# A change to a kernel

A Trainium2 kernel in Tile. Each change is traced through the code before it is run; then its result is given, and at the end why.

## The inputs

From the reference program:

~~~python
D_MODEL = 1024
BATCH = 1
SEQ = 256
DEPTH = 2
GRID_W = 64
CTX_LEN = 256
N_EVEN = (DEPTH + 1) // 2
N_ODD = DEPTH // 2
EPS = 1e-6
A_CH = D_MODEL // 2
CONV_K = 31
B_CH = D_MODEL // 2
B_HEADS = 8
B_HD = B_CH // B_HEADS
CHUNK = 128
IN_E = 2 * A_CH + 2 * B_CH
QK_NOPE = 128
QK_ROPE = 64
V_HD = 128
MLA_HEADS = D_MODEL // V_HD
Q_RANK = 384
KV_RANK = 256
IN_O = Q_RANK + KV_RANK + QK_ROPE
ROPE_AXIS = QK_ROPE // 2
ROPE_FREQS = ROPE_AXIS // 2
ROPE_BASE = 10000.0
Q_BLOCK = 128
ATTN_SCALE = (QK_NOPE + QK_ROPE) ** -0.5
D_FF = 2816
N_EXPERTS = 8
TOP_K = 2
D_EXPERT = 3584
kernel_name = 'hybrid_conv_gmlp_mla_moe_dit'
_drawn_inputs = setup_inputs
def setup_inputs(seed: int = 0) -> dict:
    key = jax.random.key(seed)
    ks = iter(jax.random.split(key, 64))
    def nrm(shape, s=1.0):
        return jax.random.normal(next(ks), shape, jnp.float32) * s
    def gain(shape):
        return 1.0 + nrm(shape, 0.02)
    D = D_MODEL
    return {
        'x': nrm((BATCH, SEQ, D)),
        'c': nrm((BATCH, D)),
        'ctx': nrm((BATCH, CTX_LEN, D)),
        'c_ctx': nrm((D,)),
        'w_ada': nrm((DEPTH, D, 6 * D), 0.5 * D ** -0.5),
        'b_ada': nrm((DEPTH, 6 * D), 0.02),
        'norm_g': gain((DEPTH, 2, D)),
        'e_w_in': nrm((N_EVEN, D, IN_E), D ** -0.5),
        'e_conv_w': nrm((N_EVEN, CONV_K, A_CH), CONV_K ** -0.5),
        'e_conv_b': nrm((N_EVEN, A_CH), 0.02),
        'e_ln_a_g': gain((N_EVEN, A_CH)),
        'e_ln_a_b': nrm((N_EVEN, A_CH), 0.02),
        'e_ln_v_g': gain((N_EVEN, B_CH)),
        'e_ln_v_b': nrm((N_EVEN, B_CH), 0.02),
        'e_w_s': nrm((N_EVEN, B_HEADS, CHUNK, CHUNK), CHUNK ** -0.5),
        'e_b_s': gain((N_EVEN, B_HEADS, CHUNK)),
        'e_w_out': nrm((N_EVEN, A_CH + B_CH, D), (A_CH + B_CH) ** -0.5),
        'e_ffn_w1': nrm((N_EVEN, D, D_FF), D ** -0.5),
        'e_ffn_w3': nrm((N_EVEN, D, D_FF), D ** -0.5),
        'e_ffn_w2': nrm((N_EVEN, D_FF, D), D_FF ** -0.5),
        'o_w_in': nrm((N_ODD, D, IN_O), D ** -0.5),
        'o_g_q': gain((N_ODD, Q_RANK)),
        'o_g_kv': gain((N_ODD, KV_RANK)),
        'o_w_uq': nrm((N_ODD, Q_RANK, MLA_HEADS * (QK_NOPE + QK_ROPE)), Q_RANK ** -0.5),
        'o_w_ukv': nrm((N_ODD, KV_RANK, MLA_HEADS * (QK_NOPE + V_HD)), KV_RANK ** -0.5),
        'o_w_o': nrm((N_ODD, MLA_HEADS * V_HD, D), (MLA_HEADS * V_HD) ** -0.5),
        'o_router': nrm((N_ODD, D, N_EXPERTS), D ** -0.5),
        'o_exp_w1': nrm((N_ODD, N_EXPERTS, D, D_EXPERT), D ** -0.5),
        'o_exp_w3': nrm((N_ODD, N_EXPERTS, D, D_EXPERT), D ** -0.5),
        'o_exp_w2': nrm((N_ODD, N_EXPERTS, D_EXPERT, D), D_EXPERT ** -0.5),
        'final_g': gain((D,)),
    }
def setup_inputs(seed=0):
    import zlib
    import numpy as np
    out = dict(_drawn_inputs(seed))
    spreads = {}
    factors = {'ctx': 2.992,
     'norm_g': 3.029,
     'e_conv_b': 8.0,
     'e_ln_a_g': 22.596,
     'e_ln_a_b': 25.029,
     'e_ln_v_g': 8.0,
     'e_ln_v_b': 8.0,
     'e_b_s': 8.0,
     'o_g_q': 8.0,
     'o_g_kv': 8.0,
     'final_g': 19.71}
    for name, (base, spread) in spreads.items():
        noise = np.random.default_rng([zlib.crc32(name.encode()), seed]).standard_normal(out[name].shape)
        drawn = base * np.exp(spread * noise) if base else spread * noise
        out[name] = __import__('jax').numpy.asarray(drawn.astype(out[name].dtype))
    for name, factor in factors.items():
        out[name] = (out[name] * factor).astype(out[name].dtype)
    return out
~~~

## The kernel

This version passes the check below. Parts that the changes do not touch are left out, as marked.

~~~python
from contextlib import ExitStack
import numpy as np
import concourse.bacc as bacc
import concourse.bass as bass
import concourse.tile as tile
from concourse import mybir
from concourse.bass_utils import run_bass_kernel_spmd
from concourse._compat import with_exitstack
F32 = mybir.dt.float32
F32R = mybir.dt.float32r
I32 = mybir.dt.int32
AF = mybir.ActivationFunctionType
ALU = mybir.AluOpType
AX = mybir.AxisListType
PSUM = bass.MemoryType.PSUM
P = 128
D = 1024
KD = D // P
TX = 256
# ... lines 20 to 26 stand in the diff
FF_CUT = (0, 8, 15, 22)
HEADS = 8
ATTN_SCALE = 192 ** -0.5
N_EXP = 8
LATE = 8
ROOM = 2048
ROOMS = 8
MORE = 5
D_EXP = 3584
N_J = D_EXP // 512
CAP = P
_PRM = {}
_at = 0
for _n, _w in (("cc", 16), ("ng", 64), ("bada", 192), ("cw", 4 * CONV_K), ("cb", 4), ("lag", 4), ("lab", 4),
               ("gq", 3), ("gkv", 2), ("fg", 8), ("rt", 64)):
    _PRM[_n] = (_at, _w)
# ... lines 43 to 46 left out
for _n, _w in (("ident", 128), ("tri", 128), ("iota", 128), ("lt", 64)):
# ... lines 48 to 52 left out
for _n, _w in (("cos", 256), ("sin", 256), ("both", 256), ("fold", 128), ("swap", 128), ("first", 1)):
# ... lines 54 to 56 left out
class Stream:
    def __init__(self, nc, pool, specs, loads_ahead, splits_ahead):
        self.nc, self.pool = nc, pool
        self.specs = specs
        self.loads_ahead, self.splits_ahead = loads_ahead, splits_ahead
        self.raws = {}
        self.order = []
        for s in specs:
            if s[1] not in self.order:
                self.order.append(s[1])
        self.pos = {k: i for i, k in enumerate(self.order)}
        self.last = {}
        for i, s in enumerate(specs):
            self.last[s[1]] = i
        self.src = {s[1]: s[2] for s in specs}
        self.at = {s[0]: i for i, s in enumerate(specs)}
# ... lines 73 to 91 stand in the diff
                self.nc.sync.dma_start(raw[:, c], src[:, c])
            self.raws[key] = raw
            self.loaded += 1
    def split_to(self, n):
        while self.split < min(n, len(self.specs)):
            name, key, _, off, size, exact = self.specs[self.split]
            self.load_to(self.pos[key] + 1)
            raw = self.raws[key][:, off : off + size]
            if exact:
                self.done[name] = raw
            else:
                if name in self.lent:
                    wh, wl = self.lent.pop(name)
                else:
                    wh = self.pool.tile([P, 1024], F32R, tag="wh", name=f"wh{self.split}")
                    wl = self.pool.tile([P, 1024], F32R, tag="wl", name=f"wl{self.split}")
                self.nc.scalar.copy(wh[:, :size], raw)
                self.nc.vector.tensor_sub(wl[:, :size], raw, wh[:, :size].bitcast(F32))
                self.done[name] = (wh, wl)
            if self.last[key] == self.split:
                del self.raws[key]
            self.split += 1
    def get(self, name):
        i = self.at[name]
        self.load_to(self.pos[self.specs[i][1]] + 1 + self.loads_ahead)
        self.split_to(i + 1 + self.splits_ahead)
        return self.done.pop(name)
def weight_order(w):
    specs = []
    def chunk(key, src, parts, exact=False):
        at, n = 0, 0
        while parts:
            piece, size = [], 0
            while parts and size + parts[0][1] <= ROOM:
                piece.append((parts[0][0], size, parts[0][1]))
                size += parts.pop(0)[1]
            for name, off, cols in piece:
                specs.append((name, (key, n), src[:, at : at + size], off, cols, exact))
            at, n = at + size, n + 1
    def ada(l, *cs):
        for c in cs:
            chunk(("ada", l, c), w["ada"][l, c], [(f"ada{l}_{c}_{h}", 2048) for h in range(2)], True)
    ada(0, 0)
    chunk(("win", 0), w["win"][0], [(f"win0{m}", 1024) for m in range(4)])
    ada(0, 1, 2, 3)
    chunk(("win", 1), w["win"][1], [(f"win1{m}", 1024) for m in range(4)])
    ada(0, 4, 5)
# ... lines 139 to 147 stand in the diff
        n = len(specs)
        chunk(("ffn", i), w["f13"][i], [(f"f{h}_{2 * i + f}", 1024) for f in range(2) for h in (1, 3)])
        ffn[2 * i], ffn[2 * i + 1] = specs[n : n + 2], specs[n + 2 : n + 4]
        del specs[n:]
    specs += ffn.pop(0) + ffn.pop(1)
    for t in range(3):
        for f in range(FF_CUT[t], FF_CUT[t + 1]):
            specs += ffn.pop(f, [])
        nk = FF_CUT[t + 1] - FF_CUT[t]
        for g in range(2):
            chunk(("f2", t, g), w[f"f2{t}"][g], [(f"f2_{t}_{4 * g + m}", nk * P) for m in range(4)])
    chunk("owin_kv", w["owkv"], [(f"owkv{m}", 1024) for m in range(3)])
    ada(1, 3, 4, 5)
    chunk("owin_q", w["owq"], [(f"owq{m}", 1024) for m in range(3)])
    ada(1, 6, 7)
    late = []
    for p in range(4):
        chunk(("pair", p), w["opair"][p], [(f"qr{p}", 384), (f"k{p}", 512), (f"qn{p}", 768), (f"v{p}", 512)])
        if p:
            late.append(specs.pop())
            specs += late[p - 2 : p - 1]
            ada(1, 7 + p)
    specs.append(late[2])
    for g in range(2):
        chunk(("wo", g), w["wo"][g], [(f"wo{4 * g + m}", 1024) for m in range(4)])
    ada(1, 11)
    steps = [(e, j) for e in range(N_EXP) for j in range(N_J)]
    def second(e, j):
        chunk(("e2", e, j), w["e2"][e, j], [(f"e2_{e}_{j}_{f}", 1024) for f in range(4)])
    for i, (e, j) in enumerate(steps):
# ... lines 178 to 182 left out
        for h in range(2):
            chunk(("e13", e, j, h), w["e13"][e, j, h], [(f"e13_{e}_{j}_{4 * h + k}", 1024) for k in range(4)])
        if i and not end:
            second(*steps[i - 1])
    specs += held
    second(*steps[-1])
    return specs
@with_exitstack
def trunk(ctx: ExitStack, tc, w, out, taps=None):
    nc = tc.nc
    taps = taps or {}
    const = ctx.enter_context(tc.tile_pool(name="const", bufs=1))
    wp = ctx.enter_context(tc.tile_pool(name="wp", bufs=4))
    ps = ctx.enter_context(tc.tile_pool(name="ps", bufs=1, space=PSUM))
    tmp = ctx.enter_context(tc.tile_pool(name="tmp", bufs=6))
    small = ctx.enter_context(tc.tile_pool(name="small", bufs=2))
    n_mm = [0]
    def bank(kind="mm"):
        if kind == "mm":
            i = n_mm[0] % 6
            n_mm[0] += 1
            kind = "A" if i < 4 else "B"
        bufs = {"A": 4, "B": 2, "C": 2}[kind]
        return ps.tile([P, 512], F32, tag=kind, bufs=bufs, name=f"bank{kind}")
    def scratch(dtype=F32):
        return tmp.tile([P, T], dtype, tag="tmp", name="scratch")
    def mm3(acc, wh, wl, ah, al, first, last):
        nc.tensor.matmul(acc, wh, ah, start=first, stop=False)
        nc.tensor.matmul(acc, wh, al, start=False, stop=False)
        nc.tensor.matmul(acc, wl, ah, start=False, stop=last)
    def hilo(hi, lo, src):
        nc.scalar.copy(hi, src)
        nc.vector.tensor_sub(lo, src, hi.bitcast(F32))
    def tap(name, ap):
        if name in taps:
            nc.sync.dma_start(taps[name], ap)
    prm = const.tile([P, N_PRM], F32, name="prm")
    nc.sync.dma_start(prm, w["prm"])
    right = ExitStack()
    xp = right.enter_context(tc.tile_pool(name="xp", bufs=1, side="right"))
# ... lines 223 to 229 stand in the diff
    def prm_(n):
        return prm[:, _PRM[n][0] : _PRM[n][0] + _PRM[n][1]]
    def cst_(n):
        return cst[:, _CST[n][0] : _CST[n][0] + _CST[n][1]]
    ident = cst_("ident")
    eps = const.tile([P, 1], F32, name="eps")
    nc.vector.memset(eps, EPS)
    ones = const.tile([P, P], F32, name="ones")
# ... lines 238 to 266 stand in the diff
        return l, c, acc, rows
    def ada_finish(l, c, acc, rows):
        for b in range(4):
            nc.tensor.transpose(acc[:, b * P : (b + 1) * P], rows[:, b * P : (b + 1) * P], ident)
        parts = acc.rearrange("p (b q r) -> p b r q", b=4, q=4)[:, :, :2, :]
        nc.vector.tensor_reduce(out=adaT[:, l, c], in_=parts, axis=AX.X, op=ALU.add)
        nc.vector.tensor_add(adaT[:, l, c], adaT[:, l, c], bada[:, l, c])
        s, c6 = c // 6, c % 6
        if c6 < 4:
            k = slice(2 * c6, 2 * c6 + 2)
            nc.vector.scalar_tensor_tensor(out=gsc[:, l, s, k, :], in0=adaT[:, l, c, 2:4, :], scalar=1.0,
                                           in1=ng[:, l, s, k, :], op0=ALU.add, op1=ALU.mult)
    def ada(l, *chunks):
        last = None
        for c in chunks:
            now = ada_sums(l, c)
            if last:
                ada_finish(*last)
            last = now
        ada_finish(*last)
# ... lines 287 to 289 left out
    class Sum:
        def __init__(self, n):
            self.n, self.acc, self.last = n, None, None
        def square(self, ap):
            if self.acc is None:
                self.acc = small.tile([P, T], F32, tag="sum", name="sum", bufs=2)[:, : self.n]
                nc.scalar.activation(self.acc, ap, AF.Square)
            else:
                if self.last is not None:
                    nc.vector.tensor_add(self.acc, self.acc, self.last)
                self.last = scratch()[:, : self.n]
                nc.scalar.activation(self.last, ap, AF.Square)
        def roots(self, count, then=None):
            nt = self.n // P
            t = bank("C")
            for j, part in enumerate((self.acc, self.last)):
                for i in range(nt):
                    nc.tensor.matmul(t[:, i : i + 1], part[:, i * P : (i + 1) * P], ones[:, 0:1],
                                     start=(i == 0 and j == 0), stop=(i == nt - 1 and j == 1))
            r = small.tile([P, 8], F32, tag="root", name="root")
            nc.scalar.activation(r[:, :nt], t[:, :nt], AF.Sqrt, bias=eps, scale=1.0 / count)
            if then:
                ready_for(then, r)
            nc.vector.reciprocal(r[:, 4 : 4 + nt], r[:, :nt])
            return r[:, 4 : 4 + nt]
        def rstd(self, count, then=None, between=None):
            r = self.roots(count, then)
            if between:
                between()
            out = bank()[:, : self.n]
            for i in range(self.n // P):
                nc.tensor.matmul(out[:, i * P : (i + 1) * P], r[:, i : i + 1].to_broadcast([P, P]), ident,
                                 start=True, stop=True)
            return out
    def outer(names, hi, lo, n_tok=T):
        accs = [bank() for _ in names]
        parts = [ws.get(nm) for nm in names]
        cut = KD - 3
        for k in range(cut):
            for acc, (wh, wl) in zip(accs, parts):
                mm3(acc[:, :n_tok], wh[:, k * P : (k + 1) * P], wl[:, k * P : (k + 1) * P], hi(k), lo(k), k == 0, False)
        for m, (acc, (wh, wl)) in enumerate(zip(accs, parts)):
            for k in range(cut, KD):
                mm3(acc[:, :n_tok], wh[:, k * P : (k + 1) * P], wl[:, k * P : (k + 1) * P], hi(k), lo(k), False, k == KD - 1)
            yield m, acc
    def one(name, hi, lo, n_tok, nk=KD):
        acc = bank()
        wh, wl = ws.get(name)
        for k in range(nk):
# ... lines 339 to 350 stand in the diff
            nc.vector.scalar_tensor_tensor(out=lo[:, c], in0=n[:, c], scalar=shift(l, s, k, r), in1=hi[:, c].bitcast(F32),
                                           op0=ALU.add, op1=ALU.subtract)
    def residual(k, acc, s):
        for r in range(2):
# ... lines 355 to 367 stand in the diff
        return [hq.tile([P, 4, T], F32R, tag="hq", name="hq") for _ in range(4)]
    def operand():
        h = quads()
        return (lambda k: h[k // 4][:, k % 4, :]), (lambda k: h[2 + k // 4][:, k % 4, :])
# ... lines 372 to 377 stand in the diff
        tap_l = mix.tile([P, CONV_K], F32R, name="tap_l")
        half = CONV_K // 2
# ... lines 380 to 386 stand in the diff
        nc.gpsimd.memset(mean_w, 1.0 / 512)
        taps_left = []
        def pair(ap):
            return ap.rearrange("p (r t) -> p r t", r=2)
        def tap_step(m, j):
            o, i = pair(cv[:, m, :]), pad[:, m, :, j : j + TX]
            if j == (PE_TAPS if m == 3 else 0):
                nc.vector.tensor_scalar(out=o, in0=i, scalar1=cw[:, m, j : j + 1], scalar2=prm_("cb")[:, m : m + 1],
                                        op0=ALU.mult, op1=ALU.add)
            else:
                nc.vector.scalar_tensor_tensor(out=o, in0=i, scalar=cw[:, m, j : j + 1], in1=o,
                                               op0=ALU.mult, op1=ALU.add)
        def glu(m, val, gate):
            sg = scratch()
            nc.scalar.activation(sg, gate, AF.Sigmoid)
            nc.vector.tensor_mul(pad[:, m, :, half : half + TX], pair(val), pair(sg))
# ... lines 403 to 420 stand in the diff
        got = {}
        accs = [bank() for _ in range(4)]
        parts = []
# ... lines 424 to 443 stand in the diff
            got[m] = one(f"win1{m}", hi, lo, T)
            if m == 0:
                nc.sync.dma_start(ws_t, w["ws"])
                nc.sync.dma_start(bc, w["bc"])
                nc.sync.dma_start(cst[:, P:], w["cst"][:, P:])
# ... lines 449 to 454 stand in the diff
            wh, wl = ws.get(f"winv{q}")
            for kk in range(2):
                k = 2 * q + kk
                c = slice(kk * 512, (kk + 1) * 512)
                for t in range(4):
                    tk = slice(t * P, (t + 1) * P)
                    nc.tensor.matmul(vacc[t], hi(k)[:, tk], wh[:, c], start=(k == 0), stop=False)
# ... lines 462 to 491 stand in the diff
            for t in range(4):
                for hd in (2 * m, 2 * m + 1):
                    o = 64 * (hd % 2)
                    nc.tensor.matmul(sacc[o : o + 64, t * P : (t + 1) * P], vs[t][:, hd * 64 : (hd + 1) * 64],
                                     ws_t[:, hd, :], start=True, stop=True, tile_position=(0, o))
            s = scratch()
            bb = bc[:, 2, m * P : (m + 1) * P].unsqueeze(1).to_broadcast([P, 4, P])
# ... lines 499 to 512 stand in the diff
                nc.vector.tensor_add(cv[:, 3, :], cv[:, 3, :], acc3)
            nc.tensor.matmul(mean, mean_w, cv[:, m, :], start=(m == 0), stop=(m == 3))
        var = Sum(T)
# ... lines 516 to 541 stand in the diff
    hi, lo = operand()
    modulated(0, rstd, 0, 1, hi(0), lo(0))
    ada_finish(*due[0])
    due.append(ada_sums(1, 2))
    modulated(1, rstd, 0, 1, hi(1), lo(1))
    ada_finish(*due[1])
    for k in range(2, KD):
        modulated(k, rstd, 0, 1, hi(k), lo(k))
    ada_finish(*due[2])
    with tc.tile_pool(name="ffn", bufs=1, side="right", reuse_waits="tile") as fp:
        gh = fp.tile([P, 8, T], F32R, name="gh")
        gl = fp.tile([P, 8, T], F32R, name="gl")
        def act(i, a1, a3):
            s = scratch()
            nc.scalar.activation(s, a1, AF.Silu)
            g = scratch()
            nc.vector.tensor_mul(g, s, a3)
            hilo(gh[:, i, :], gl[:, i, :], g)
            return s
        st = Sum(T)
        for t in range(3):
            f0, f1 = FF_CUT[t], FF_CUT[t + 1]
            f = f0
            if t == 0:
                got = []
                for m, acc in outer(["f1_0", "f3_0", "f1_1", "f3_1"], hi, lo):
                    got.append(acc)
# ... lines 569 to 583 left out
    due = [ada_sums(1, 3)]
    rstd = st.rstd(D, None, lambda: due.append(ada_sums(1, 4, "mm")))
    hi, lo = operand()
# ... lines 587 to 596 left out
    lp = right.enter_context(tc.tile_pool(name="lp", bufs=1, side="right", reuse_waits="tile"))
# ... lines 598 to 607 left out
    with tc.tile_pool(name="latent", bufs=1, side="left", reuse_waits="tile") as lt:
# ... lines 609 to 611 left out
        for m, acc in outer([f"owkv{m}" for m in range(3)], hi, lo):
# ... lines 613 to 634 left out
        due = [ada_sums(1, 6)]
# ... lines 636 to 644 left out
    op = left.enter_context(tc.tile_pool(name="heads", bufs=1, side="left", reuse_waits="tile"))
    att = ExitStack()
    late = att.enter_context(tc.tile_pool(name="late", bufs=2, side="left", reuse_waits="tile"))
    ap = att.enter_context(tc.tile_pool(name="att", bufs=2, side="left", reuse_waits="tile"))
    o_h = op.tile([P, HEADS, TX], F32R, name="o_h")
    o_l = op.tile([P, HEADS, TX], F32R, name="o_l")
    def project(p):
        wh, wl = ws.get(f"qr{p}")
        turn = bank()
# ... lines 654 to 658 left out
        wh, wl = ws.get(f"k{p}")
# ... lines 660 to 676 left out
        wh, wl = ws.get(f"qn{p}")
        acc = bank()
# ... lines 679 to 712 left out
    def values(p):
        wh, wl = ws.get(f"v{p}")
# ... lines 715 to 729 left out
    def attend(p, probs, v_h, v_l):
        for b in range(2):
            pt_h = late.tile([P, 4, TX], F32R, tag="pt_h", name="pt_h")
            pt_l = late.tile([P, 4, TX], F32R, tag="pt_l", name="pt_l")
            for qt in range(2):
                tp = bank("C")
                for t in range(4):
                    nc.tensor.transpose(tp[:, t * P : (t + 1) * P], probs[2 * b + qt][:, t * P : (t + 1) * P], ident)
                c = slice(qt * P, (qt + 1) * P)
                hilo(pt_h[:, :, c], pt_l[:, :, c], tp.rearrange("p (t q) -> p t q", t=4))
            if b == 0 and p < 3:
                extra = ada_sums(1, 8 + p, "mm")
            acc = bank()[:, :TX]
            hd = slice(b * P, (b + 1) * P)
            for t in range(4):
                mm3(acc, v_h[:, t, hd], v_l[:, t, hd], pt_h[:, t, :], pt_l[:, t, :], t == 0, t == 3)
            hilo(o_h[:, 2 * p + b, :], o_l[:, 2 * p + b, :], acc)
        if p < 3:
            ada_finish(*extra)
# ... lines 749 to 755 left out
        if p:
            v = values(p)
        o = attend(p, probs, *v)
    att.close()
# ... lines 760 to 769 stand in the diff
    acc = bank("C")
    for k in range(KD):
        nc.tensor.matmul(acc[:N_EXP, :1], rt[:, k, :], shift(1, 1, k, 0), start=(k == 0), stop=(k == KD - 1))
    col = rp.tile([N_EXP, 1], F32, name="col")
    nc.vector.tensor_copy(col, acc[:N_EXP, :1])
    nc.tensor.matmul(acc[:, :N_EXP], col.to_broadcast([N_EXP, P]), ident[:N_EXP, :N_EXP], start=True, stop=True)
# ... lines 776 to 780 left out
    raw_lg = bank("C")
    st = Sum(TX)
    ready_for(AF.Sqrt, o)
    def logits(k):
        for t in range(2):
            nc.tensor.matmul(raw_lg[:, t * 8 : t * 8 + 8], x1[:, k, t * P : (t + 1) * P], rtg[:, k, :],
                             start=(k == 0 and t == 0), stop=(k == KD - 1 and t == 1))
# ... lines 788 to 794 stand in the diff
        nc.scalar.activation(xg[:, m, :], x1[:, m, :], AF.Copy, scale=gain(1, 1, m, 0))
        if 0 < m <= 7:
            logits(m - 1)
    tap("att", x1)
    left.close()
    mo = left.enter_context(tc.tile_pool(name="moe", bufs=1, side="left", reuse_waits="tile"))
    tok_h = mo.tile([P, 2, D], F32R, name="tok_h")
    tok_l = mo.tile([P, 2, D], F32R, name="tok_l")
# ... lines 803 to 808 left out
    turned_x = [[bank() for _ in range(2)] for _ in range(2)]
    def turn_x(k):
        for t in range(2):
            nc.tensor.transpose(turned_x[t][k // 4][:, k % 4 * P : (k % 4 + 1) * P], xg[:, k, t * P : (t + 1) * P], ident)
    in_order = ExitStack()
    in_order.enter_context(tc.manual_schedule(engines={mybir.EngineType.PE, mybir.EngineType.Activation, mybir.EngineType.DVE}))
    for k in range(0, 4):
        turn_x(k)
    r = st.roots(D)
    for k in range(7, 8):
        logits(k)
    for t in range(2):
        nc.vector.scalar_tensor_tensor(out=lg[:, t, :], in0=raw_lg[:, t * 8 : t * 8 + 8], scalar=r[:, t : t + 1], in1=base,
                                       op0=ALU.mult, op1=ALU.add)
# ... lines 823 to 863 left out
            r = small.tile([P, 8], F32, tag="root", name="root")
# ... lines 865 to 883 left out
        acc = bank("C")
# ... lines 885 to 894 left out
    with tc.tile_pool(name="exp", bufs=2, side="right", reuse_waits="tile") as ep:
# ... lines 896 to 899 left out
            return ep.tile([P, 2, D], F32R, tag="xe", name="xe", bufs=2) if n_slots[0] % 3 else third()
        def hots(p):
            G = ep.tile([P, 2, 2, CAP], F32R, tag="G", name="G", bufs=1)
# ... lines 903 to 906 left out
        def gather(p):
            xe = [slots().rearrange("p h (k s) -> p h k s", k=KD) for _ in range(2)]
# ... lines 909 to 920 left out
        def spread(p):
            G, tp = Gs.pop(p), bank("C")
# ... lines 923 to 939 left out
        ws.splits_ahead = 3
# ... lines 941 to 960 left out
        def up(e, j):
            xe = xes[e]
            a1, a3 = ps.tile([P, 512], F32, tag="A", bufs=4, name="a1"), ps.tile([P, 512], F32, tag="A", bufs=4, name="a3")
            for k in range(KD):
                wh, wl = ws.get(f"e13_{e}_{j}_{k}")
# ... lines 966 to 978 left out
        def turn(g, last=False):
            tp = bank("C")
# ... lines 981 to 990 left out
        def down(e, j, t_h, t_l, fs=range(4)):
            if j == 0:
                ys[e] = [ps.tile([P, 512], F32, tag="B", bufs=2, name="yb") for _ in range(2)]
            yb = ys[e]
            for f in fs:
                wh, wl = ws.get(f"e2_{e}_{j}_{f}")
                first, last = j == 0 and f == 0, j == N_J - 1 and f == 3
# ... lines 998 to 1081 left out
        def overflow():
            G = ep.tile([P, 2, 2, CAP], F32R, tag="G", name="G", bufs=1)[:, 0].bitcast(F32)
# ... lines 1084 to 1086 left out
            xe, y = room[:, 0, :].rearrange("p (k s) -> p k s", k=KD), room[:, 1, :]
            def places(e, first):
                tp = bank("C")
# ... lines 1090 to 1098 left out
            for e in range(N_EXP):
# ... lines 1100 to 1112 left out
                for j in range(N_J):
                    a1, a3 = bank("A"), bank("A")
                    for k in range(KD):
                        if k % 2 == 0:
                            raw = wp.tile([P, ROOM], F32, tag="raw", name="raw", bufs=ROOMS)
# ... lines 1118 to 1125 left out
                    tp = bank("C")
# ... lines 1127 to 1129 left out
                    for f in range(4):
                        if f % 2 == 0:
                            raw = wp.tile([P, ROOM], F32, tag="raw", name="raw", bufs=ROOMS)
# ... lines 1133 to 1180 left out
def _tiles(wt, cols):
    wt = wt[:, cols] if cols is not None else wt
# ... lines 1183 to 1187 left out
def layouts(x, c, ctx, c_ctx, w_ada, b_ada, norm_g, e_w_in, e_conv_w, e_conv_b, e_ln_a_g, e_ln_a_b, e_ln_v_g, e_ln_v_b,
# ... lines 1189 to 1221 left out
    for t in range(3):
        wt = e_ffn_w2[0][FF_CUT[t] * P : FF_CUT[t + 1] * P]
# ... lines 1224 to 1257 left out
~~~

## The check

Each version is built for the chip and then run in the instruction-level simulator with its race detector on. The run must end, and the outputs must be finite and agree with the reference within bounds. A version can fail by a data race, a semaphore race, a deadlock, NaN or inf, wrong values, a read of memory that it has not written, or a refusal by the build. The simulator fills memory that was never written with NaN and refuses most reads of bytes that still belong to an earlier tile. Tile gives a tile its slot at its first write; tiles of one tag take their slots in the order in which the code first writes them, while other ready work may be reordered; a deadlock over slots is found when the kernel is built.

## Change 1, to the kernel above

~~~diff
--- before.py
+++ after.py
@@ -20,7 +20,7 @@
 T = 512
 EPS = 1e-6
 CONV_K = 31
-PE_TAPS = 16
+PE_TAPS = 14
 PADW = TX + CONV_K - 1
 GRID_W = 64
 N_FF = 22
@@ -73,19 +73,23 @@
         self.loaded = 0
         self.split = 0
         self.done = {}
-        self.extra = None
+        self.extra, self.turn = None, 0
         self.lent = {}
     def more_room(self, pool, n):
-        self.extra, self.n_extra, self.since = pool, n, self.loaded
+        self.extra, self.n_extra, self.turn = pool, n, 0
     def load_to(self, n):
         while self.loaded < min(n, len(self.order)):
             key = self.order[self.loaded]
             src = self.src[key]
             w = src.shape[1]
-            pool, bufs = self.pool, ROOMS
-            if self.extra and (self.loaded - self.since) % (ROOMS + self.n_extra) < self.n_extra:
-                pool, bufs = self.extra, self.n_extra
-            raw = pool.tile([P, ROOM], F32, tag="raw", name=f"raw{self.loaded}", bufs=bufs)
+            if key in self.lent:
+                raw = self.lent.pop(key)()
+            else:
+                pool, bufs = self.pool, ROOMS
+                if self.extra and self.turn % (ROOMS + self.n_extra) < self.n_extra:
+                    pool, bufs = self.extra, self.n_extra
+                raw = pool.tile([P, ROOM], F32, tag="raw", name=f"raw{self.loaded}", bufs=bufs)
+                self.turn += 1
             n_dma = 2 if self.loaded in (2, 3) or len(self.order) - self.loaded <= LATE else 1
             for i in range(n_dma):
                 c = slice(i * w // n_dma, (i + 1) * w // n_dma)
@@ -139,9 +143,10 @@
     chunk("winv", w["win"][2], [(f"winv{q}", 1024) for q in range(4)])
     ada(0, 6, 7)
     chunk("winu", w["win"][3], [(f"winu{m}", 1024) for m in range(4)])
-    ada(0, 8, 9, 10, 11)
     for h in range(2):
         chunk(("wout", h), w["wout"][h], [(f"wout{h}{q}", 1024) for q in range(4)])
+        if h == 0:
+            ada(0, 8, 9, 10, 11)
     ada(1, 0, 1, 2)
     ffn = {}
     for i in range(N_FF // 2):
@@ -223,7 +228,7 @@
     xT = xp.tile([P, KD, T], F32, name="xT")
     cst = const.tile([P, N_CST], F32, name="cst")
     nc.sync.dma_start(cst[:, :P], w["cst"][:, :P])
-    ws = Stream(nc, wp, weight_order(w), 7, 1)
+    ws = Stream(nc, wp, weight_order(w), 7, 0)
     for i in range(4):
         nc.sync.dma_start(xT[:, 2 * i : 2 * i + 2, :], w["x"][:, 2 * i : 2 * i + 2, :])
     ws.load_to(8)
@@ -238,29 +243,31 @@
     nc.vector.memset(ones, 1.0)
     cs = const.tile([P, KD, 32], F32, name="cs")
     nc.vector.memset(cs, 0.0)
+    idle = const.tile([P, 1], F32, name="idle")
+    def ready_for(func, after):
+        nc.scalar.activation(idle, after[:, 0:1], func, bias=eps, scale=0.0)
+    ready_for(AF.Silu, eps)
     nc.scalar.activation(cs[:, :, :2], prm_("cc").rearrange("p (k m) -> p k m", k=KD), AF.Silu)
     adaT = const.tile([P, 2, 12, 4, 2], F32, name="adaT")
     gsc = const.tile([P, 2, 2, KD, 2], F32, name="gsc")
     ng = prm_("ng").rearrange("p (l s k r) -> p l s k r", l=2, s=2, k=KD)
     bada = prm_("bada").rearrange("p (l c b r) -> p l c b r", l=2, c=12, b=4)
-    idle = const.tile([P, 1], F32, name="idle")
     def shift(l, s, k, r):
         return adaT[:, l, 6 * s + k // 2, k % 2, r : r + 1]
     def gain(l, s, k, r):
         return gsc[:, l, s, k, r : r + 1]
     def gated(l, s, k, r):
         return adaT[:, l, 6 * s + 4 + k // 4, k % 4, r : r + 1]
-    def ready_for(func, after):
-        nc.scalar.activation(idle, after[:, 0:1], func, bias=eps, scale=0.0)
     def ada_sums(l, c, kind="C", rows=True):
-        wt = [ws.get(f"ada{l}_{c}_{h}").rearrange("p (k n) -> p k n", k=4) for h in range(2)]
         acc = bank(kind)
-        for i in range(2):
-            for q in range(4):
-                k = 2 * q + i
-                nc.tensor.matmul(acc[32 * q : 32 * q + 32, :], cs[:, k, :], wt[k // 4][:, k % 4, :],
-                                 start=(i == 0), stop=(i == 1), tile_position=(0, 32 * q))
+        for h in range(2):
+            ada_half(l, c, h, acc)
         return ada_rows(l, c, acc) if rows else (l, c, acc)
+    def ada_half(l, c, h, acc):
+        wt = ws.get(f"ada{l}_{c}_{h}").rearrange("p (k n) -> p k n", k=4)
+        for q in range(4):
+            nc.tensor.matmul(acc[32 * q : 32 * q + 32, :], cs[:, 4 * h + q, :], wt[:, q, :],
+                             start=(h == 0), stop=(h == 1), tile_position=(0, 32 * q))
     def ada_rows(l, c, acc):
         rows = scratch()
         nc.scalar.copy(rows, acc)
@@ -339,12 +346,16 @@
             mm3(acc[:, :n_tok], wh[:, k * P : (k + 1) * P], wl[:, k * P : (k + 1) * P], hi(k), lo(k), k == 0, k == nk - 1)
         return acc
     x1 = const.tile([P, KD, TX], F32, name="x1")
-    def modulated(k, rstd, l, s, hi, lo):
+    def modulated(k, rstd, l, s, hi, lo, between=None):
         n = scratch()
         for r in range(2):
             c = slice(r * TX, (r + 1) * TX)
             nc.vector.scalar_tensor_tensor(out=n[:, c], in0=xT[:, k, c], scalar=gain(l, s, k, r), in1=rstd[:, c],
                                            op0=ALU.mult, op1=ALU.mult)
+        if between:
+            between()
+        for r in range(2):
+            c = slice(r * TX, (r + 1) * TX)
             nc.scalar.activation(hi[:, c], n[:, c], AF.Identity, bias=shift(l, s, k, r))
         for r in range(2):
             c = slice(r * TX, (r + 1) * TX)
@@ -355,13 +366,25 @@
             c = slice(r * TX, (r + 1) * TX)
             nc.vector.scalar_tensor_tensor(out=xT[:, k, c], in0=acc[:, c], scalar=gated(0, s, k, r),
                                            in1=xT[:, k, c], op0=ALU.mult, op1=ALU.add)
+    start = ExitStack()
+    start.enter_context(tc.manual_schedule(engines={mybir.EngineType.PE, mybir.EngineType.Activation, mybir.EngineType.DVE}))
+    ready_for(AF.Sqrt, cs[:, 0, :])
+    def warm(n, by=ones):
+        for _ in range(n):
+            nc.tensor.matmul(bank("B")[:, : by.shape[1]], ones, by, start=True, stop=True)
+    warm(13)
     st = Sum(T)
     for k in range(KD):
         st.square(xT[:, k, :])
-    for k in range(KD):
-        nc.tensor.matmul(bank("C"), ones, xT[:, k, :], start=True, stop=True)
-    rstd = st.rstd(D)
-    ada(0, 0)
+        if k in (0, 1, 4, 5, 6):
+            warm(1, xT[:, k, :])
+    acc = bank("C")
+    rstd = st.rstd(D, None, lambda: ada_half(0, 0, 0, acc))
+    warm(1, xT[:, 0, :])
+    ada_half(0, 0, 1, acc)
+    warm(2)
+    ada_finish(*ada_rows(0, 0, acc))
+    warm(1, xT[:, 0, :])
     left = ExitStack()
     hq = left.enter_context(tc.tile_pool(name="hq", bufs=4, side="left", reuse_waits="tile"))
     def quads():
@@ -372,6 +395,8 @@
     hi, lo = operand()
     with tc.tile_pool(name="mix", bufs=1, side="right", reuse_waits="tile") as mix:
         ws_t = mix.tile([P, 8, P], F32, name="ws_t")
+        pad_h = mix.tile([P, 2, PADW], F32R, name="pad_h")
+        pad_l = mix.tile([P, 2, PADW], F32R, name="pad_l")
         bc = mix.tile([P, 3, 512], F32, name="bc")
         pad = mix.tile([P, 4, 2, PADW], F32, name="pad")
         tap_h = mix.tile([P, CONV_K], F32R, name="tap_h")
@@ -380,7 +405,7 @@
         nc.gpsimd.memset(pad[:, :, :, :half], 0.0)
         nc.gpsimd.memset(pad[:, :, :, half + TX :], 0.0)
         cv = mix.tile([P, 4, T], F32, name="cv")
-        u = mix.tile([P, 4, T], F32, name="u")
+        lend = mix.tile([P, 4 * T], F32R, tag="u", name="lend", bufs=1)
         cw = prm_("cw").rearrange("p (m j) -> p m j", m=4)
         hilo(tap_h, tap_l, cw[:, 3, :])
         mean_w = mix.tile([P, P], F32, name="mean_w")
@@ -403,18 +428,17 @@
             taps_left.extend([lambda j=j: tap_step(m, j) for j in range(PE_TAPS if m == 3 else 0, CONV_K)])
         def conv_products():
             acc = bank()
-            pad_h = mix.tile([P, 2, PADW], F32R, tag="v", name="pad_h", bufs=4)
-            pad_l = mix.tile([P, 2, PADW], F32R, tag="v", name="pad_l", bufs=4)
-            hilo(pad_h, pad_l, pad[:, 3])
             for j in range(PE_TAPS):
                 if j % 2 == 0:
-                    d = mix.tile([P, 2, 2, P], F32R, tag="v", name="d", bufs=4)
-                for i, tp in enumerate((tap_h, tap_l)):
-                    nc.scalar.activation(d[:, j % 2, i, :], ident, AF.Copy, scale=tp[:, j : j + 1].bitcast(F32))
-                mm3(pair(acc), d[:, j % 2, 0, :], d[:, j % 2, 1, :], pad_h[:, :, j : j + TX], pad_l[:, :, j : j + TX],
+                    d = scratch(F32R)
+                    for i in range(4):
+                        if j + i // 2 < PE_TAPS:
+                            tap = (tap_h, tap_l)[i % 2][:, j + i // 2 : j + i // 2 + 1]
+                            nc.scalar.activation(d[:, i * P : (i + 1) * P], ident, AF.Copy, scale=tap.bitcast(F32))
+                c = j % 2 * 2 * P
+                mm3(pair(acc), d[:, c : c + P], d[:, c + P : c + 2 * P], pad_h[:, :, j : j + TX], pad_l[:, :, j : j + TX],
                     j == 0, j == PE_TAPS - 1)
-                fill(1)
-            return acc
+                yield acc
         def fill(n):
             run(taps_left[:n])
             del taps_left[:n]
@@ -424,20 +448,49 @@
         def first(m, k):
             wh, wl = parts[m]
             mm3(accs[m], wh[:, k * P : (k + 1) * P], wl[:, k * P : (k + 1) * P], hi(k), lo(k), k == 0, k == KD - 1)
-        for k in range(KD):
-            if k % 2 == 0:
-                if k:
-                    ada(0, k // 2)
+        ws.lent["win10"] = lend[:, :1024], lend[:, 1024:]
+        for k in range(2):
+            modulated(k, rstd, 0, 0, hi(k), lo(k), lambda: ws.split_to(ws.split + 1))
+            parts.append(ws.get(f"win0{k}"))
+        ws.split_to(ws.split + 2)
+        parts += [ws.get(f"win0{m}") for m in (2, 3)]
+        for m, k in ((0, 0), (1, 0), (0, 1), (1, 1)):
+            first(m, k)
+            warm(2)
+        acc = bank("C")
+        ada_half(0, 1, 0, acc)
+        ada_half(0, 1, 1, acc)
+        adas = ada_rows(0, 1, acc)
+        for k in range(2):
+            first(2, k)
+        ada_finish(*adas)
+        for k in range(2):
+            first(3, k)
+        warm(1, xT[:, 0, :])
+        order = (0, 2, 1, 3)
+        for c in range(1, 4):
+            for k in (2 * c, 2 * c + 1):
                 modulated(k, rstd, 0, 0, hi(k), lo(k))
-                if k == 0:
-                    parts += [ws.get(f"win0{m}") for m in range(4)]
-                modulated(k + 1, rstd, 0, 0, hi(k + 1), lo(k + 1))
-            if 0 < k < 6:
-                for m in range(4):
-                    first(m, k - 1)
-        for m in (0, 2, 1, 3):
-            for k in range(5, KD):
-                first(m, k)
+            if c < 3:
+                acc = bank("C")
+                ada_half(0, c + 1, 0, acc)
+                for m in order[:2]:
+                    first(m, 2 * c)
+                ada_half(0, c + 1, 1, acc)
+                adas = ada_rows(0, c + 1, acc)
+                for m in order[2:]:
+                    first(m, 2 * c)
+                ada_finish(*adas)
+                for m in order:
+                    first(m, 2 * c + 1)
+        ready_for(AF.Sigmoid, hi(KD - 1).bitcast(F32))
+        ws.split_to(ws.split + 1)
+        for pair_ in ((0, 2), (1, 3)):
+            for k in (KD - 2, KD - 1):
+                for m in pair_:
+                    first(m, k)
+        start.close()
+        ws.splits_ahead = 1
         for m in range(2):
             glu(m, accs[m], accs[2 + m])
         for m in range(4):
@@ -449,6 +502,7 @@
             if m % 2:
                 glu(2 + m // 2, got[m - 1], got[m])
             fill(6)
+        u = mix.tile([P, 4, T], F32, tag="u", name="u", bufs=1)
         ada(0, 4, 5)
         vacc = [bank() for _ in range(4)]
         for q in range(4):
@@ -462,30 +516,34 @@
                     nc.tensor.matmul(vacc[t], hi(k)[:, tk], wl[:, c], start=False, stop=False)
                     nc.tensor.matmul(vacc[t], lo(k)[:, tk], wh[:, c], start=False, stop=(k == KD - 1))
             fill(6)
+        ws.splits_ahead = 2
         ada(0, 6, 7)
-        vs, stats = [], small.tile([P, 4, 2], F32, tag="vstat", name="vstat", bufs=1)
+        hilo(pad_h, pad_l, pad[:, 3])
+        vs, stats = [], small.tile([P, 4, 4], F32, tag="vstat", name="vstat", bufs=1)
+        total, off, dev, root = (stats[:, i, :] for i in range(4))
         for t in range(4):
             v = mix.tile([P, T], F32, tag="v", name="v", bufs=4)
-            nc.scalar.activation(v, vacc[t], AF.Gelu_apprx_tanh)
-            bn = small.tile([P, 6], F32, tag="bn", name="bn")
-            nc.vector.bn_stats(bn, v)
-            nc.vector.bn_aggr(stats[:, t, :], bn)
+            nc.scalar.activation(v, vacc[t], AF.Gelu_apprx_tanh, accum_out=total[:, t : t + 1])
             vs.append(v)
             fill(2)
-        vr = small.tile([P, 4], F32, tag="vr", name="vr", bufs=1)
-        nc.scalar.activation(vr, stats[:, :, 1], AF.Sqrt, bias=eps)
-        nc.vector.reciprocal(vr, vr)
+        nc.vector.tensor_scalar_mul(off, total, -1.0 / 512)
+        for t in range(4):
+            nc.scalar.activation(scratch(), vs[t], AF.Square, bias=off[:, t : t + 1], accum_out=dev[:, t : t + 1])
+        nc.scalar.activation(root, dev, AF.Sqrt, bias=eps, scale=1.0 / 512)
+        nc.vector.reciprocal(root, root)
+        nc.vector.tensor_mul(off, off, root)
         for t in range(4):
             v = vs[t]
-            nc.vector.tensor_scalar(out=v, in0=v, scalar1=stats[:, t, 0:1], scalar2=vr[:, t : t + 1],
-                                    op0=ALU.subtract, op1=ALU.mult)
+            nc.scalar.activation(v, v, AF.Identity, bias=off[:, t : t + 1], scale=root[:, t : t + 1])
             nc.gpsimd.tensor_mul(v, v, bc[:, 0, :])
             nc.gpsimd.tensor_add(v, v, bc[:, 1, :])
             fill(2)
+        late = ExitStack()
+        late.enter_context(tc.manual_schedule(engines={mybir.EngineType.PE, mybir.EngineType.Activation, mybir.EngineType.DVE}))
         for m in range(4):
             uacc = one(f"winu{m}", hi, lo, T)
+            fill((9, 5, 4, 0)[m])
             nc.scalar.activation(u[:, m, :], uacc, AF.Gelu_apprx_tanh)
-            fill(6)
         y = quads()
         for m in range(4):
             sacc = bank()
@@ -499,14 +557,31 @@
             nc.vector.tensor_add(s.rearrange("p (c i) -> p c i", c=4), sacc.rearrange("p (c i) -> p c i", c=4), bb)
             nc.gpsimd.tensor_mul(u[:, m, :], u[:, m, :], s)
             fill(2)
-        acc3 = conv_products()
-        for m in range(4):
-            hilo(y[0][:, m, :], y[2][:, m, :], u[:, m, :])
+        for j, acc3 in enumerate(conv_products()):
+            fill(1 if j < 6 else 0)
+            if j in (2, 5, 8, 11):
+                m = (2, 5, 8, 11).index(j)
+                hilo(y[0][:, m, :], y[2][:, m, :], u[:, m, :])
+        ready_for(AF.Sqrt, u[:, 3, :])
+        st = Sum(T)
+        def mix_out(h):
+            for q in range(4):
+                wh, wl = ws.get(f"wout{h}{q}")
+                for m in (2 * q, 2 * q + 1):
+                    acc = bank()
+                    for k in range(4):
+                        c = slice((m % 2 * 4 + k) * P, (m % 2 * 4 + k + 1) * P)
+                        mm3(acc, wh[:, c], wl[:, c], y[h][:, k, :], y[2 + h][:, k, :], k == 0, k == 3)
+                    yield m
+                    residual(m, acc, 0)
+                    if h:
+                        st.square(xT[:, m, :])
+        mean = bank("C")
+        first_half = mix_out(0)
+        for m in first_half:
             fill(2)
-        ada(0, 8, 9, 10, 11)
-        fill(8)
-        ready_for(AF.Sqrt, u[:, 3, :])
-        mean = bank("C")
+            if m == 5:
+                break
         for m in range(4):
             if m == 3:
                 fill(len(taps_left))
@@ -516,26 +591,32 @@
         for m in range(4):
             nc.vector.tensor_sub(cv[:, m, :], cv[:, m, :], mean)
             var.square(cv[:, m, :])
-        ra = var.rstd(512, AF.Silu)
-        for m in range(4):
-            n = scratch()
+        for m in first_half:
+            pass
+        due = []
+        ra = var.rstd(512, AF.Silu, lambda: due.append(ada_sums(0, 8)))
+        due.append(ada_sums(0, 9, "mm", False))
+        ns = [scratch() for _ in range(4)]
+        for m, n in enumerate(ns):
             nc.vector.tensor_mul(n, cv[:, m, :], ra)
-            a = scratch()
-            nc.scalar.activation(a, n, AF.Silu, bias=prm_("lab")[:, m : m + 1], scale=prm_("lag")[:, m : m + 1])
+        for m, a in enumerate(ns):
+            nc.scalar.activation(a, a, AF.Silu, bias=prm_("lab")[:, m : m + 1], scale=prm_("lag")[:, m : m + 1])
             hilo(y[1][:, m, :], y[3][:, m, :], a)
-        st = Sum(T)
+            if m == 0:
+                ada_finish(*due[0])
+            elif m == 1:
+                due[1] = ada_rows(*due[1])
+                due.append(ada_sums(0, 10))
+                ada_finish(*due[1])
+            elif m == 2:
+                due.append(ada_sums(0, 11, "mm"))
         ready_for(AF.Sqrt, a)
-        for h in range(2):
-            for q in range(4):
-                wh, wl = ws.get(f"wout{h}{q}")
-                for m in (2 * q, 2 * q + 1):
-                    acc = bank()
-                    for k in range(4):
-                        c = slice((m % 2 * 4 + k) * P, (m % 2 * 4 + k + 1) * P)
-                        mm3(acc, wh[:, c], wl[:, c], y[h][:, k, :], y[2 + h][:, k, :], k == 0, k == 3)
-                    residual(m, acc, 0)
-                    if h:
-                        st.square(xT[:, m, :])
+        for d in due[2:]:
+            ada_finish(*d)
+        ws.splits_ahead = 1
+        late.close()
+        for m in mix_out(1):
+            pass
     tap("mix", xT)
     due = [ada_sums(1, 0)]
     rstd = st.rstd(D, AF.Silu, lambda: due.append(ada_sums(1, 1, "mm")))
@@ -760,10 +841,9 @@
     right.close()
     more = right.enter_context(tc.tile_pool(name="more", bufs=1, side="right", reuse_waits="tile"))
     ws.more_room(more, MORE)
-    def third():
-        return more.tile([P, 2, D], F32R, tag="xe", name="xe", bufs=1)
-    early = third()
-    ws.lent["e13_0_0_3"] = early[:, 0, :], early[:, 1, :]
+    def third(dtype=F32R):
+        return more.tile([P, 2, D], dtype, tag="xe", name="xe", bufs=1)
+    ws.lent[ws.order[ws.loaded + 8]] = lambda: third(F32).rearrange("p a d -> p (a d)")
     rt = prm_("rt").rearrange("p (k e) -> p k e", k=KD)
     route = ExitStack()
     rp = route.enter_context(tc.tile_pool(name="route", bufs=1, side="right", reuse_waits="tile"))
@@ -788,7 +868,7 @@
     for m in range(KD):
         acc = one(f"wo{m}", lambda k: o_h[:, k, :], lambda k: o_l[:, k, :], TX)
         if m == KD - 1:
-            ws.split_to(ws.at["e13_0_0_3"] + 1)
+            ws.split_to(ws.at["e13_0_0_2"] + 1)
         nc.vector.scalar_tensor_tensor(out=x1[:, m, :], in0=acc[:, :TX], scalar=gated(1, 0, m, 0),
                                        in1=x1[:, m, :], op0=ALU.mult, op1=ALU.add)
         st.square(x1[:, m, :])
~~~

### Trace

1. Hunks, in order.
 - `PE_TAPS` goes from 16 to 14.
 - `Stream` gains `turn`, and whole raw rooms can be lent by key.
 - `ada(0, 8..11)` moves between the two `wout` chunks.
 - Initial splits-ahead becomes 0.
 - `idle` and `ready_for` move up, and a Silu call is added.
 - `ada_sums` is split into `ada_half` pieces (banks C or mm).
 - `modulated` gains `between`.
 - A manual schedule `start` with `warm` matmuls (tag B) opens.
 - `pad_h`/`pad_l` get their own space; `lend` and `u` share a tag.
 - `conv_products` becomes a generator over tag `tmp`.
 - v statistics use `accum_out`.
 - A manual schedule `late` covers the u, convolution and first `wout` half.
 - `third` is lent as a raw room.

2. `ada_half`. The old `k = 2 * q + i` becomes `4 * h + q`. Half 0 puts k=0..3 in quadrants 0..3 and half 1 adds k=4..7, so each k appears once. `ada_finish` reduces over q, so the regrouping gives the same sum. Each start clears only its own bank and quadrant: the Trainium skill's PSUM page states the zero region is the bank times the quadrants written. Groups in four quadrants stay independent.

3. Does `start` run out of `wh` slots (4)? Spec indices: ada0_0 is 0–1, win00..03 are 2–5, ada0_1..3 are 6–11, win10 is 12. With splits-ahead 0, the two `between` calls split 2 and 3, then `split_to(ws.split + 2)` takes 4 and 5: four slots full. The ada pieces are exact and take none. The later `split_to(ws.split + 1)` reaches 12, whose name is in `lent`, so it writes `lend`. Without that, the copy would hold up the ACT order until the matmuls behind it in the code free a slot; the loan spares that wait.

4. Order of products and modulation. k=0,1 are issued for all four m; c=1,2 issue 2c and 2c+1 for all m; the closing pair loop issues 6 and 7. Each m starts at k=0 and stops at 7. `modulated(2c)` needs chunk c: chunk 1 is finished before the loop, and chunks 2 and 3 inside trips 1 and 2. The reads follow their writes.

5. Banks in `start`. Counter: rstd takes 0 (A), `accs` take 1..4, so A, A, A, B. A is full with four. `warm` uses B without moving the counter; once `accs[3]` is written, the other B slot serves `warm`, whose tiles have no reader. C has `t` and one ada accumulator. Trip c's accumulator is finished before the next is written. No wait points forward.

6. Raw rooms. A get at position p loads through p+7, which finds a slot once the chunks through p-1 are released. In `ada_half`, half 0's matmuls are issued before half 1's get. Split chunks are released by copies already issued.

7. `lend` and `u`: both 8192 bytes, tag `u`, one buffer. The last read of `lend` is win10's products; the first write of `u` is the winu gelu. Single slot, ordered by release.

8. Are taps complete when `mean` reads `cv`? Total is 3·31 + 17 = 110, and m=0..2 need 93. Fills: win1 24, winv 24, v loops 8+8, winu 9+5+4+0, sacc 8, conv 6, first half six trips of 2 = 12. The sum is 108, above 93. At m=3, `fill(len(taps_left))` drains the last two before `acc3` is added. Row 3 is initialised at `j == PE_TAPS`, and the range also starts there. The append order sits in omitted lines, but the old `extend` lists each m in turn.

9. `conv_products`. `d` holds hi j, lo j, hi j+1, lo j+1 in four 128-column blocks; `c = j % 2 * 2 * P` picks the right pair. For j=12, the last even trip, j+1=13 is below 14, so all four are written. `pad_h` is written by `hilo` after glu(3). `hilo(y[0]...)` fires at j=2, 5, 8, 11, all reached, so all of `y[0]`, `y[2]` exists before `mix_out(0)`.

10. `late` slots. `wh`: winu2's get splits wout00 into winu0's slot, whose products are issued; the same shift holds through wout03. Specs 36 onward are exact. The generator pauses at m=5 with its residual pending. Its bank is counter 27 (A), beside `acc3` at 21 (A); the A bank at 24 was freed by residual(2) earlier. Resuming issues residual(5) first, and wout03 is got before ada0_8.
 `tmp` (6): four `ns` plus rows of 8 make five; at m=1 rows 9 and 10 join only ns2 and ns3. C: `mean`, then `t` and ada 8, then 10 after 8 is finished. The mm accumulators 9 and 11 get A slots. Nothing waits on its own future.

11. v statistics: `off` is -mean, `dev` sums (v+off)², root is 1/sqrt(dev/512+eps), and v·root + off·root is the normalised v. Scale and bias are [P,1] operands, legal on ScalarE. The values match up to rounding.

12. Space in `mix`. Tag `v` shrinks from 4×2304 to 4×2048, and two 2304-byte tiles are added: +3584. Printed tiles sum to 14560 const, 98304 wp, 12288 tmp, 16384 xT, 32768 hq, 4224 small and 49344 mix: 227872 of 229376 bytes. Before, it was about 224350, so the passing kernel already exceeded 208 KiB and the build must give more. Other `small` tiles are in omitted lines, so this cannot be closed exactly.

13. Lent room. `ws.order[ws.loaded + 8]` is a tuple key not yet loaded; `load_to` pops it and calls `third(F32)`, 2048 columns like any room. The string check in `split_to` cannot collide. The split at m=7 now stops at e13_0_0_2: wo7 plus three is four slots. The next use of `third` by `slots` waits for its splits; the gather timing is in omitted lines.

14. Weighing: no printed line shows a fault. The riskiest access is the early win10 split, closed by its loan of `lend`. Space in `mix` and the later `third` hand-over remain as residual risks. The forecast is a pass.

Verdict before the run: it passes the check (chance of passing: 76 in 100).

### Result

The version passed the check.

## Why change 1 passed

A near version deadlocked:

~~~text
DeadlockException: Deadlock detected!
Tile wh5_275 (needed by I-277, InstTensorCopy from kernel.py::108) is waiting for a slot of tag 'wh' of pool 'wp' (bufs=3); all of that tag's slots are held by wh2_250, wh3_263, wh4_271.
Tile raw13_360 (needed by I-361, InstDMACopy from kernel.py::92) is waiting for a slot of tag 'raw' of pool 'wp' (bufs=8); all of that tag's slots are held by raw10_279, raw11_310, raw12_316, raw3_89, raw6_96, raw7_98, raw8_197, raw9_258.
If the tiles on a line above must be live at the same time, raise bufs= for their tag or give some of them another tag.
  line 1330, in kernel: with tile.TileContext(nc, schedule_with_timeline_sim=False) as tc:
~~~

From that version to this one (the hunks that bear on the fault; 8 others are left out):

~~~diff
--- before.py
+++ after.py
@@ -194,5 +198,5 @@
     taps = taps or {}
     const = ctx.enter_context(tc.tile_pool(name="const", bufs=1))
-    wp = ctx.enter_context(tc.tile_pool(name="wp", bufs=3))
+    wp = ctx.enter_context(tc.tile_pool(name="wp", bufs=4))
     ps = ctx.enter_context(tc.tile_pool(name="ps", bufs=1, space=PSUM))
     tmp = ctx.enter_context(tc.tile_pool(name="tmp", bufs=6))
~~~

The tightest place is the four first `win0` pieces. `for k in range(2)` and `ws.split_to(ws.split + 2)` split specs 2 to 5, and all four pairs stay live: the last products, at k = 6 and 7, come after `first(3, k)` for k = 0, 1. The `start` manual schedule includes PE, so PE keeps that order. `tc.tile_pool(name="wp", bufs=4)` gives exactly four `wh` and four `wl` slots. `ws.lent["win10"]` sends the next split, spec 12, into `lend`, so no fifth slot is needed before the products finish.

The near version had `bufs=3`. Names come from `name=f"wh{self.split}"`, so `wh2`, `wh3`, `wh4` are win00 to win02 and `wh5` is win03. Its copy waits for a slot that only later products of the first three release, while `first(3, 0)` stands before those in PE order. The second line likely follows: `raw3` holds win02 and win03 and cannot be released before win03 is split, and `raw6` awaits `ada_half(0, 2, 0, acc)`, issued after `first(3, k)`. The rule comes from the message and the printed order: tiles live together need a slot each. The kernel before the change already had `bufs=4`.

On a chip. No chip run of this version is shown, and a pass in the simulator leaves that open.

The trace in hindsight. Step 3 decided it: it counted specs 2–5, "four slots full", and saw that `lent` takes win10 elsewhere; the near version, one slot short, stopped at win03. Two side remarks are false, without changing the forecast. Step 8 says the tap append order sits in omitted lines, but `taps_left.extend` stands in the diff as an unchanged line of `glu`, and the `glu` calls are printed in the order m = 0 to 3. Step 10 says "Specs 36 onward are exact", but that holds only through 43: with `ws.splits_ahead = 2` the gets of ada0_11 split specs 44 and 45, wout10 and wout11, into slots of first-half pieces whose products are already issued. The recount agrees on 108 fills against 93 needed, bank counters 21, 24 and 27, and 227872 bytes of printed tiles. The pass settles step 12's doubt on space and step 13's on the `third` hand-over, as far as build and simulator go. Steps 12 (other `small` tiles) and 13 (gather timing) rested partly on left-out lines.

To carry over. When a change puts an engine under a manual schedule, count the split tiles of each tag that stay live until that engine's last products, and check that every further split issued before those products has a slot or a loan.
